# A change to a kernel

A Trainium2 kernel in raw Bass. Each change is traced through the code before it is run; then its result is given, and at the end why.

## The inputs

From the reference program:

~~~python
D_MODEL = 1024
BATCH = 1
SEQ = 512
DEPTH = 1
CHUNK = 64
HEAD_DIM = 64
H_SB = 8
H_CH = 8
W_SB = H_SB * HEAD_DIM
W_CH = H_CH * HEAD_DIM
MIX_WIDTH = W_SB + W_CH
LOOKBACK = 8
BAND = (LOOKBACK + 1) * CHUNK
REL_CLIP = 128
Q_BLOCK = 128
D_FF = 2816
PLE_DIM = 256
EPS = 1e-6
NEG_INF = -1e30
DEPTH_2 = 4
N_MIXERS = 4
CONV_WIDTH = 1024
CONV_K = 3
FOX_HEADS = 8
FOX_HEAD_DIM = 128
FOX_WIDTH = FOX_HEADS * FOX_HEAD_DIM
GDN_HEADS = 8
GDN_HEAD_DIM = 128
GDN_WIDTH = GDN_HEADS * GDN_HEAD_DIM
GDN_CONV_K = 4
GDN_CHUNK = 64
SWA_HEADS = 16
SWA_KV_HEADS = 4
SWA_GROUP = SWA_HEADS // SWA_KV_HEADS
SWA_HEAD_DIM = 64
SWA_WIDTH = SWA_HEADS * SWA_HEAD_DIM
SWA_KV_WIDTH = SWA_KV_HEADS * SWA_HEAD_DIM
WINDOW = 128
ROPE_THETA = 10000.0
N_CONV_LAYERS = (DEPTH_2 + 3) // 4
N_FOX_LAYERS = (DEPTH_2 + 2) // 4
N_GDN_LAYERS = (DEPTH_2 + 1) // 4
N_SWA_LAYERS = DEPTH_2 // 4
_drawn_inputs = setup_inputs
def setup_inputs(seed=0):
    out = dict(first_inputs(seed))
    for name, value in second_inputs(seed + 1).items():
        if name != "x":
            out[name + "_2"] = value
    return out
def setup_inputs(seed=0):
    import zlib
    import numpy as np
    out = dict(_drawn_inputs(seed))
    spreads = {}
    factors = {'rel_bias': 6.57, 'g_ffn2_post': 3.311, 'swa_sinks_2': 30.22}
    for name, (base, spread) in spreads.items():
        noise = np.random.default_rng([zlib.crc32(name.encode()), seed]).standard_normal(out[name].shape)
        drawn = base * np.exp(spread * noise) if base else spread * noise
        out[name] = __import__('jax').numpy.asarray(drawn.astype(out[name].dtype))
    for name, factor in factors.items():
        out[name] = (out[name] * factor).astype(out[name].dtype)
    return out
~~~

## The kernel

This version passes the check below. Parts that the changes do not touch are left out, as marked.

~~~python
from contextlib import ExitStack
import numpy as np
import concourse.bass as bass
from concourse import mybir
F32 = mybir.dt.float32
F32R = mybir.dt.float32r
I32 = mybir.dt.int32
ALU = mybir.AluOpType
ACT = mybir.ActivationFunctionType
P = 128
SEQ = 512
D = 1024
DB = D // P
TB = SEQ // P
# ... lines 15 to 17 left out
DOWN = -(-FB // WB)
PLE = 256
EPS = 1e-6
NEG = -1e30
REL = 128
HD = 64
H8 = 8
RAW = 4
SPLIT = 4
# ... lines 27 to 29 left out
def kernel_program(nc, I, out):
    top = ExitStack()
    with top:
        def sem(name):
            return top.enter_context(nc.semaphore(name))
        def sb(name, shape, dt=F32, ctx=top):
            return ctx.enter_context(nc.sbuf_tensor(name, shape, dt))
# ... lines 37 to 54 left out
        def mix_block(k):
            group, part = k // 3, k % 3
# ... lines 57 to 142 left out
        F = sb("F", [P, DB, SEQ])
# ... lines 144 to 146 left out
        acc = sb("acc", [P, SEQ])
        sq = sb("sq", [P, 2, SEQ])
        rcol = sb("rms_col", [P, TB])
        rstd = sb("rstd", [P, SEQ])
        ident = sb("ident", [P, P])
        ones = sb("ones", [P, P])
        vA = sb("vA", [P, P])
        vB = sb("vB", [P, 97])
        half = sb("half", [P, 2, DB])
        banks8 = top.enter_context(nc.psum_tensor("ps", [P, 8, SEQ], F32))
        ps = [banks8[:, b, :] for b in range(8)]
# ... lines 158 to 208 left out
        def split_lo(dve, name, i, j, ahead=HEAD):
# ... lines 210 to 215 left out
            nc.vector.tensor_tensor(wl[s][:, 0:kb, :], raw[r][:, 0:kb, :], wh[s][:, 0:kb, :].bitcast(F32),
                                    ALU.subtract).then_inc(lo_done, 1)
# ... lines 218 to 240 left out
            pe.matmul(o, wh[s][:, kb, :], x_lo, start=False, stop=False)
            return pe.matmul(o, wl[s][:, kb, :], x_hi, start=False, stop=stop)
        xs_hi, xs_lo = sem("x_hi_done"), sem("x_lo_done")
        h_new, h_pool = sem("h_new"), sem("h_new_pool")
        f_scaled = sem("f_scaled")
        sq_done, acc_done = sem("sq_done"), sem("acc_done")
# ... lines 247 to 253 stand in the diff
                for t in range(TB):
                    m = pe.matmul(ps[STAT][:, q * TB + t:q * TB + t + 1], src[:, t * P:t * P + P], ones[:, 0:1],
                                  start=True, stop=True)
                m.then_inc(stat_mm, 1)
        def inverse_dve(dve, at, width):
            dve.wait_ge(stat_mm, 2 * at + 2)
            nc.vector.tensor_scalar(rcol[:, :], ps[STAT][:, 0:TB], 1.0 / width, EPS, ALU.mult, ALU.add).then_inc(ms_done, 1)
            dve.wait_ge(ms_done, 2 * at + 1)
            nc.vector.scalar_tensor_tensor(out=rcol[:, :], in0=ps[STAT][:, TB:2 * TB], scalar=1.0 / width, in1=rcol[:, :],
                                           op0=ALU.mult, op1=ALU.add).then_inc(ms_done, 1)
# ... lines 264 to 268 left out
        def spread_pe(pe, at):
            pe.wait_ge(root_done, at + 1)
            for t in range(TB):
                m = pe.transpose(ps[STAT][:, t * P:t * P + P], rcol[:, t:t + 1].broadcast_to([P, P]), ident[:, :])
            m.then_inc(spread, 1)
        def rstd_dve(dve, at):
            n["rstd"] += 1
            dve.wait_ge(spread, at + 1)
            nc.vector.tensor_copy(rstd[:, :], ps[STAT][:, :]).then_inc(rstd_done, 1)
        class Prologue:
            def __init__(self, gain=None, update=None, squares=True):
                self.gain, self.update, self.squares = gain, update, squares
                self.x0, self.h0, self.fs0 = n["x"], n["h"], n["fs"]
                self.sq0, self.acc0, self.stat0 = n["sq"], n["acc"], n["stat"]
                n["x"] += DB
                if update is not None:
                    self.root = n["stat"] - 1
                    n["h"] += DB // 2
                    n["fs"] += DB
                if squares:
                    n["sq"] += DB
                    n["acc"] += DB - 1
                self.sums = (n["acc"], n["sq"])
            def act(self, act, after=()):
                after = dict(after)
                for b in range(DB):
# ... lines 295 to 299 left out
                    nc.scalar.activation(xh[:, b, :], h[:, b, :], ACT.Copy, scale=g).then_inc(xs_hi, 1)
                    if self.squares:
                        if b >= 2:
                            act.wait_ge(acc_done, self.acc0 + b - 1)
                        nc.scalar.activation(sq[:, b % 2, :], h[:, b, :], ACT.Square).then_inc(sq_done, 1)
            def dve(self, dve, after=()):
                after = dict(after)
                for b in range(DB):
                    if b in after:
                        after[b](dve)
                    if self.update is not None:
                        if b == 0:
                            dve.wait_ge(spread, self.root + 1)
                        nc.vector.scalar_tensor_tensor(out=F[:, b, :], in0=F[:, b, :], scalar=self.update[:, b:b + 1],
                                                       in1=ps[STAT][:, :], op0=ALU.mult, op1=ALU.mult).then_inc(f_scaled, 1)
                        if b % 2 == 0:
                            dve.wait_ge(f_scaled, self.fs0 + b + 1)
                            nc.vector.tensor_tensor(h[:, b, :], F[:, b, :], h[:, b, :], ALU.add).then_inc(h_new, 1)
# ... lines 318 to 324 left out
            def low(self, dve, b):
                dve.wait_ge(xs_hi, self.x0 + b + 1)
                if self.gain is None:
                    nc.vector.tensor_tensor(xl[:, b, :], h[:, b, :], xh[:, b, :].bitcast(F32),
                                            ALU.subtract).then_inc(xs_lo, 1)
# ... lines 330 to 339 left out
            def add(self, pool, b):
                pool.wait_ge(f_scaled, self.fs0 + b + 1)
                nc.gpsimd.tensor_tensor(h[:, b, :], F[:, b, :], h[:, b, :], ALU.add).then_inc(h_pool, 1)
        def sum_squares(pool, sq0, acc0, add=None):
# ... lines 344 to 352 left out
        def head_mm(pe, tiles, t, b, x_ready, x_hi, x_lo):
# ... lines 354 to 359 left out
            for g in tiles:
                last = pe.matmul(ps[g][:, :], wh[(t + g) % SPLIT][:, b, :], x_lo[:, b, :], start=False, stop=b == DB - 1)
# ... lines 362 to 372 left out
        def pe_tiles(pe, name, x_hi, x_lo, ev0, x_ready=None, parts=1, sums=None, at=None,
                     beside=None, loop_end=None, x_pe=None, amid=None, bank_of=None, x_at=None):
            def body(i, j):
                r, s, kb, t, got = tile_at(name, i, j, 0)
                o, bank, part = output_of(i, j, parts)
# ... lines 378 to 398 left out
                for b in range(kb):
# ... lines 400 to 404 left out
                    last = mm3(pe, ps[bank][:, :], s, b, x_hi[:, xb, :], x_lo[:, xb, :],
# ... lines 406 to 419 left out
            n["ev"] += tiles_of[name]
# ... lines 421 to 521 left out
        with boot:
# ... lines 523 to 528 left out
            with nc.Block() as block:
# ... lines 530 to 543 left out
                def _(pool):
# ... lines 545 to 547 left out
                    nc.gpsimd.affine_select(out=ident[:, :], in_=ident[:, :], compare_op=ALU.not_equal, fill=1.0,
                                            base=0, pattern=[[-1, P]], channel_multiplier=1).then_inc(const, 1)
# ... lines 550 to 651 left out
        def down_bank(i, j):
            o, bank, part = output_of(i, j, DOWN)
            return 4 + o if o < 2 else bank
        def post_out(block, name, x_hi, x_lo, parts=1, x=None, x_at=None):
# ... lines 656 to 670 left out
            def _(act):
                if x_act is not None:
                    x_act(act)
                def body(i, j):
                    split_hi(act, name, i, j)
                    o, bank, part = output_of(i, j, parts)
# ... lines 677 to 767 left out
        def final(sums):
            with ExitStack() as c:
# ... lines 770 to 778 left out
                with nc.Block() as block:
# ... lines 780 to 803 left out
                    def _(act):
                        for b in range(0, DB, 2):
                            nc.scalar.activation(fo[:, b, :], h[:, b, :], ACT.Copy, scale=g[:, b:b + 1]).then_inc(g_act, 1)
                        root_act(act, st)
                        act.wait_ge(root_done, st + 1)
                        for q in range(1, 2 * TB, 2):
                            act.wait_ge(ft, q + 1)
                            nc.scalar.activation(place(q), ps[q % STAT][:, :], ACT.Copy, scale=rcol[:, q % TB:q % TB + 1]).then_inc(e_act, 1)
# ... lines 812 to 825 left out
        def token_turn(v_of, blocks, dst, v_ready, bank=4):
            lots = [(t, g) for g in range(-(-blocks // 4)) for t in range(TB)]
            q00 = n["lots"]
            n["lots"] += len(lots)
            def pe_part(pe, q0=0, q1=len(lots)):
                for q in range(q0, q1):
                    t, g = lots[q]
                    if q == 0 or lots[q - 1][1] != g:
# ... lines 834 to 840 left out
            def dve_part(dve, q0=0, q1=len(lots)):
                for q in range(q0, q1):
                    t, g = lots[q]
                    w = (min(4 * g + 4, blocks) - 4 * g) * P
                    dve.wait_ge(turned, q00 + q + 1)
                    nc.vector.tensor_copy(dst[:, t, g * 4 * P:g * 4 * P + w], ps[bank + q % 2][:, 0:w]).then_inc(taken, 1)
            return pe_part, dve_part
        (scored, z_done, nm_done, p_done, ri_done, p_scaled, t_done, pt_done, pv_done, o_taken) = (
            sem(f"att_{x}") for x in ("scored", "z", "negmax", "exp", "inv", "scaled", "turned", "pt", "pv", "otaken"))
        e_sink, z_silu = sem("att_sink"), sem("swa_silu")
        def softmax_steps(name, units, groups, room, ctx, banks=((0, 1, 2), (3, 4), (5, 6))):
# ... lines 852 to 867 stand in the diff
                    u, d = s, units[s]
                    if u >= len(SC):
                        pe.wait_ge(z_done, B + u - len(SC) + 1)
                    o = ps[SC[u % len(SC)]][:, 0:d["klen"]]
                    pe.matmul(o, d["q"], d["k"], start=True, stop=True).then_inc(scored, 1)
                if 2 <= s < U + 2:
                    u, d = s - 2, units[s - 2]
                    pe.wait_ge(p_scaled, B + u + 1)
                    if u >= 2:
                        pe.wait_ge(pt_done, B + u - 1)
                    for x in range(d["klen"] // P):
                        m = pe.transpose(ps[TR[u % 2]][:, x * P:x * P + P], Z[:, u % 4, x * P:x * P + P], ident[:, :])
                    m.then_inc(t_done, 1)
                if 3 <= s < U + 3:
                    u, d = s - 3, units[s - 3]
                    g = group_of[u]
                    pe.wait_ge(pt_done, B + u + 1)
                    if g >= len(PV):
                        pe.wait_ge(o_taken, BG + g - len(PV) + 1)
                    o = ps[PV[g % len(PV)]][d["po"]:d["po"] + d["m"], d["oc"]:d["oc"] + P]
                    nk = d["klen"] // P
# ... lines 889 to 891 left out
            def dve_step(dve, s):
                if s - 4 in last_of:
                    g = last_of[s - 4]
                    dve.wait_ge(pv_done, B + s - 3)
                    nc.vector.tensor_copy(groups[g][1], groups[g][2](ps[PV[g % len(PV)]])).then_inc(o_taken, 1)
                if s < U:
                    u, d = s, units[s]
                    dve.wait_ge(scored, B + u + 1)
                    if "mask_ready" in d:
                        dve.wait_ge(*d["mask_ready"])
# ... lines 902 to 911 stand in the diff
                    den = cols[:, RS, u:u + 1]
                    nc.vector.reciprocal(cols[:, RI, u:u + 1], den).then_inc(ri_done, 1)
                    dve.wait_ge(ri_done, B + u + 1)
                    nc.vector.tensor_scalar(Z[:, u % 4, 0:d["klen"]], Z[:, u % 4, 0:d["klen"]], cols[:, RI, u:u + 1],
                                            None, ALU.mult).then_inc(p_scaled, 1)
# ... lines 917 to 925 stand in the diff
                    act.wait_ge(t_done, B + u + 1)
                    if u >= 2:
                        act.wait_ge(pv_done, B + u - 1)
                    nc.scalar.activation(PT[:, u % 2, 0:d["klen"]], ps[TR[u % 2]][:, 0:d["klen"]],
                                         ACT.Copy).then_inc(pt_done, 1)
            return pe_step, dve_step, act_step
        def softmax_attention(name, units, groups, room, ctx, pe_first=None, act_first=None):
            pe_step, dve_step, act_step = softmax_steps(name, units, groups, room, ctx)
            U = len(units)
            def pe_part(pe):
                for s in range(U + 3):
# ... lines 937 to 939 left out
            def dve_part(dve):
                for s in range(U + 5):
                    dve_step(dve, s)
            def act_part(act):
                for s in range(U + 2):
                    if act_first is not None:
                        act_first(act, s)
                    act_step(act, s)
            return pe_part, dve_part, act_part
        def pair_steps(name, pairs, groups, Z, PT, ctx, banks, pack=False, sink=None):
            N, R = len(pairs), Z.shape[1]
# ... lines 951 to 958 stand in the diff
            extra = 0 if sink is None else 1
            deep = 2 if pack else 1
            def zbuf(u, h, more=0):
                return Z[:, u % R, h, 0:pairs[u]["klen"] + more]
            def two(row, u):
                return cols[:, row, 2 * u:2 * u + 2]
# ... lines 965 to 970 left out
            def pe_step(pe, s):
                if s < N:
                    d = pairs[s]
                    if s:
                        pe.wait_ge(z_done, B + 2 * s)
                    for h in range(2):
                        pe.matmul(ps[SC[h]][:, 0:d["klen"]], d["q"][h], d["k"][h], start=True, stop=True).then_inc(scored, 1)
                if 2 <= s < N + 2:
                    u, d = s - 2, pairs[s - 2]
                    pe.wait_ge(p_scaled, B + 2 * u + 2)
                    if u >= deep:
                        pe.wait_ge(pt_done, B + 2 * (u - deep) + 2)
                    for h in range(2):
                        for x in range(d["klen"] // P):
                            m = pe.transpose(turned_out(u, h, x), zbuf(u, h)[:, x * P:x * P + P], ident[:, :])
                        m.then_inc(t_done, 1)
                if 3 <= s < N + 3:
                    u, d = s - 3, pairs[s - 3]
                    pe.wait_ge(pt_done, B + 2 * u + 2)
                    if first_of.get(u):
                        pe.wait_ge(o_taken, BG + first_of[u])
                    nk = d["klen"] // P
# ... lines 993 to 998 left out
            def dve_step(dve, s):
                if s - 4 in last_of:
                    g = last_of[s - 4]
                    dve.wait_ge(pv_done, B + 2 * (s - 4) + 2)
                    nc.vector.tensor_copy(groups[g][1], ps[PV][:, :]).then_inc(o_taken, 1)
                if s < N:
                    d = pairs[s]
                    if "mask_ready" in d:
                        dve.wait_ge(*d["mask_ready"])
                    if s >= R:
                        dve.wait_ge(t_done, B + 2 * (s - R) + 2)
                    for h in range(2):
                        dve.wait_ge(scored, B + 2 * s + h + 1)
                        nc.vector.tensor_tensor_reduce(zbuf(s, h), ps[SC[h]][:, 0:d["klen"]], d["mask"][h], 1.0, NEG,
                                                       ALU.add, ALU.max, cols[:, MX, 2 * s + h:2 * s + h + 1]).then_inc(z_done, 1)
                    dve.wait_ge(z_done, B + 2 * s + 2)
                    if sink is None:
                        nc.vector.tensor_scalar(two(NM, s), two(MX, s), -1.0, None, ALU.mult).then_inc(nm_done, 2)
                    else:
                        nc.vector.scalar_tensor_tensor(out=two(NM, s), in0=two(MX, s), scalar=-1.0, in1=sink[1](s),
                                                       op0=ALU.mult, op1=ALU.min).then_inc(nm_done, 2)
                if 1 <= s < N + 1:
                    u = s - 1
                    dve.wait_ge(p_done, B + 2 * u + 2)
                    nc.vector.reciprocal(two(RI, u), two(RS, u)).then_inc(ri_done, 2)
            def pool_step(pool, s):
                if sink is not None and s < N:
                    if s >= R:
                        pool.wait_ge(t_done, B + 2 * (s - R) + 2)
                    k = pairs[s]["klen"]
                    nc.gpsimd.tensor_copy(Z[:, s % R, :, k:k + 1].rearrange("p h o -> p (h o)"), sink[0](s)).then_inc(e_sink, 1)
                if 1 <= s < N + 1:
                    u = s - 1
                    pool.wait_ge(ri_done, B + 2 * u + 2)
                    for h in range(2):
                        z = zbuf(u, h)
# ... lines 1035 to 1041 stand in the diff
                        z = zbuf(s, h, extra)
                        nc.scalar.activation(z, z, ACT.Exp, bias=cols[:, NM, 2 * s + h:2 * s + h + 1],
                                             accum_out=cols[:, RS, 2 * s + h:2 * s + h + 1]).then_inc(p_done, 1)
                if 2 <= s < N + 2:
                    u, d = s - 2, pairs[s - 2]
                    if u >= deep:
                        act.wait_ge(pv_done, B + 2 * (u - deep) + 2)
                    if pack:
                        act.wait_ge(t_done, B + 2 * u + 2)
                        nc.scalar.activation(PT[:, u % 2, :, 0:d["klen"]],
                                             ps[TR[u % 2]].rearrange("p (h k) -> p h k", h=2)[:, :, 0:d["klen"]],
                                             ACT.Copy).then_inc(pt_done, 2)
                        return
                    for h in range(2):
                        act.wait_ge(t_done, B + 2 * u + h + 1)
                        nc.scalar.activation(PT[:, 0, h, 0:d["klen"]], ps[TR[h]][:, 0:d["klen"]], ACT.Copy).then_inc(pt_done, 1)
            return pe_step, dve_step, pool_step, act_step
        with ExitStack() as c:
# ... lines 1060 to 1063 left out
            bias = sb("bias", [P, H8, SEQ], ctx=c)
# ... lines 1065 to 1074 left out
            (n_sq, n_sum, n_mm, n_ms, n_inv, n_rt, n_sp, n_rs, n_f) = (sem(f"mixnorm_{x}") for x in (
                "sq", "sum", "mm", "ms", "inv", "root", "spread", "rstd", "f"))
# ... lines 1077 to 1079 left out
            ev_mix = n["ev"]
# ... lines 1081 to 1158 left out
            def sb_pool(pool, s):
                if s < SU:
# ... lines 1161 to 1163 left out
                    nc.gpsimd.affine_select(out=v, in_=v, compare_op=ALU.is_gt, fill=0.0, base=0,
                                            pattern=[[0, 2], [1, P]], channel_multiplier=-1).then_inc(sp_d, 1)
                if 1 <= s < SU + 1:
# ... lines 1167 to 1169 left out
                    nc.gpsimd.affine_select(out=v, in_=v, compare_op=ALU.is_gt, fill=0.0, base=0,
                                            pattern=[[0, 2], [1, P]], channel_multiplier=-1).then_inc(a_d, 1)
            pairs, groups = [], []
            for pair in range(4):
                slot = (4 + pair) % 3
                for qb in range(TB):
                    klen = (qb + 1) * P
                    d = dict(klen=klen, oc=qb * P,
                             q=[qk[HD * r:HD * r + HD, slot, 0, qb * P:qb * P + P] for r in range(2)],
                             k=[qk[HD * r:HD * r + HD, slot, 1, 0:klen] for r in range(2)],
                             mask=[bias[:, 2 * pair + r, SEQ - klen:SEQ] for r in range(2)],
# ... lines 1181 to 1257 left out
            def mix_evac(dve, i, j, ev0):
                k = 4 * i + j
                group, part = k // 3, k % 3
# ... lines 1261 to 1292 left out
            def pool_tail(pool):
                nc.gpsimd.memset(nones, -1.0).then_inc(sbc, 1)
                pool.wait_ge(sbc, 1)
                nc.gpsimd.affine_select(out=ntri, in_=nones, compare_op=ALU.is_ge, fill=0.0,
                                        base=0, pattern=[[-1, P]], channel_multiplier=1).then_inc(sbc, 1)
# ... lines 1298 to 1348 left out
            def x_act(act):
                act.wait_ge(n_inv, 1)
                nc.scalar.activation(rc2, rc2, ACT.Sqrt).then_inc(n_rt, 1)
                for b in range(DB):
                    act.wait_ge(n_f, b + 1)
                    nc.scalar.activation(xh[:, b, :], F[:, b, :], ACT.Copy,
                                         scale=vA[:, col["g_out_sb"] + b:col["g_out_sb"] + b + 1]).then_inc(xs_hi, 1)
# ... lines 1356 to 1363 left out
        with ExitStack() as c:
# ... lines 1365 to 1376 left out
            with nc.Block() as block:
# ... lines 1378 to 1424 left out
                def _(pe):
# ... lines 1426 to 1430 left out
                    def body(i, j):
# ... lines 1432 to 1446 left out
                        for b in range(kb):
                            last = mm3(pe, ps[j][:, :], s, b, a[:, b, :], b_[:, b, :], b == 0, b == kb - 1)
# ... lines 1449 to 1452 left out
        with ExitStack() as c:
# ... lines 1454 to 1466 left out
            with nc.Block() as block:
# ... lines 1468 to 1487 left out
                def _(dve):
                    pro.dve(dve)
                    dve.wait_ge(cz, 2)
                    def body(i, j):
                        split_lo(dve, name, i, j)
                        if isinstance(i, int) and i == 0 and j == 0:
                            inverse_dve(dve, st, D)
                            rstd_dve(dve, st)
                            dve.wait_ge(rstd_done, n["rstd"])
                        dve.wait_ge(tile_done, i * 4 + (t0 + j + 1))
                        if j == 0:
                            nc.vector.tensor_tensor(br[:, 0, :], ps[j][:, :], rstd[:, :], ALU.mult).then_inc(evac, 1)
                        elif j == 1:
                            nc.vector.tensor_tensor(br[:, 1, :], ps[j][:, :], rstd[:, :], ALU.mult).then_inc(evac, 1)
                            dve.wait_ge(evac, i * 4 + (ev0 + 2))
                            nc.vector.tensor_tensor(br[:, 1, :], br[:, 1, :], rstd[:, :], ALU.mult).then_inc(cr, 1)
                        elif j == 2:
# ... lines 1505 to 1509 left out
                            nc.vector.scalar_tensor_tensor(out=y[:, 1, :], in0=cv[:, 0, 1:SEQ + 1], scalar=vA[:, bass.ds(i + (wcol + DB), 1)],
                                                           in1=y[:, 0, :], op0=ALU.mult, op1=ALU.add).then_inc(yd, 1)
                            dve.wait_ge(yd, i * 4 + 2)
                            nc.vector.scalar_tensor_tensor(out=y[:, 0, :], in0=cv[:, 0, 2:SEQ + 2], scalar=vA[:, bass.ds(i + (wcol + 2 * DB), 1)],
                                                           in1=y[:, 1, :], op0=ALU.mult, op1=ALU.add).then_inc(yd, 1)
                            dve.wait_ge(yd, i * 4 + 3)
                            nc.vector.tensor_tensor(y[:, 1, :], y[:, 0, :], br[:, 0, :], ALU.mult).then_inc(yd, 1)
                        else:
                            nc.vector.tensor_tensor(zs[:, 0, :], ps[j][:, :], rstd[:, :], ALU.mult).then_inc(zd, 1)
# ... lines 1519 to 1522 left out
                    steps(dve, name, body)
                @block.tensor
                def _(pe):
                    pe_tiles(pe, name, xh, xl, ev0, x_ready=pro.x0, sums=pro.sums, at=st)
            sums = resid_out("conv_out", *split_x(lambda b: yall[:, b, :]))
# ... lines 1528 to 1536 stand in the diff
            turn = token_turn(lambda b: qkv[:, 16 + b, :], 8, vt, lambda b: (evac, ev0 + 16 + b + 1))
# ... lines 1538 to 1548 stand in the diff
                else:
                    behind = 1 if isinstance(i, int) and 4 * i + j > 28 else 0
                    nc.vector.tensor_tensor(qkv[:, bass.ds(i * 4 + j - behind, 1), :], ps[j][:, :].rearrange("p (o q) -> p o q", o=1),
                                            rstd[:, :].rearrange("p (o q) -> p o q", o=1), ALU.mult).then_inc(evac, 1)
            def pe_beside(pe, k):
# ... lines 1554 to 1560 stand in the diff
                if 28 <= k < 32:
                    turn[1](dve, 2 * (k - 28), 2 * (k - 28) + 2)
# ... lines 1563 to 1584 stand in the diff
            def silu_z(act, b0, b1):
                z = qkv[:, b0:b1, :]
                act.wait_ge(evac, ev0 + b1 + (b1 > 28))
                nc.scalar.activation(z, z, ACT.Silu)
            def act_beside(act, k):
                if k == 28:
                    silu_z(act, 24, 28)
                if k == 29:
                    act.wait_ge(fd, 1)
                    nc.scalar.activation(fl[:, 1, :], fl[:, 0, :], ACT.Abs).then_inc(fd, 1)
                    act.wait_ge(fd, 2)
                    nc.scalar.activation(fl[:, 1, :], fl[:, 1, :], ACT.Exp, scale=-1.0).then_inc(fd, 1)
                    act.wait_ge(fd, 3)
                    nc.scalar.activation(fl[:, 1, :], fl[:, 1, :], ACT.Ln, bias=1.0).then_inc(fd, 1)
                if k >= 31:
                    silu_z(act, 28 + 2 * (k - 31), 30 + 2 * (k - 31))
                    for hd in (2 * (k - 31), 2 * (k - 31) + 1):
                        copy_decay(act, hd)
            in_proj("fox_in", vA[:, col["norm_w_2"] + DB:col["norm_w_2"] + 2 * DB], None, sums=sums,
# ... lines 1604 to 1628 stand in the diff
                    @block.gpsimd
                    def _(pool):
                        for u, (half, qb, hd) in enumerate(order):
                            w = (qb + 1) * P
                            pool.wait_ge(decay_in, hd + 1)
# ... lines 1634 to 1640 stand in the diff
                    @block.vector
                    def _(dve):
                        dve_p(dve)
                    @block.scalar
                    def _(act):
                        act_p(act)
            sums = resid_out("fox_out", *gate_x(lambda b: qkv[:, 24 + b, :]))
        with ExitStack() as c:
            G = sb("gdn_qkvz", [P, 4 * DB, SEQ], ctx=c)
            X = sb("gdn_slots", [P, 16, SEQ], ctx=c)
            BG = sb("gdn_bg", [2 * H8, SEQ], ctx=c)
# ... lines 1652 to 1659 left out
            (a_in, g_turned, g_ax, g_beta, g_soft, g_al, g_sq, g_ss, g_nrm, g_root, dve_link) = (
                sem(f"gdn_{x}") for x in ("ain", "turned", "ax", "beta", "soft", "al",
                                          "sq", "ss", "nrm", "root", "dvelink"))
# ... lines 1663 to 1665 left out
            ev0 = n["ev"]
# ... lines 1667 to 1680 left out
            tt = F[:, :, :].rearrange("p m (t q) -> p (m t) q", t=TB)
# ... lines 1682 to 1694 left out
            def kn(m):
                return sq[:, m % 2, :]
            def lt(m):
                return F[:, m, :]
# ... lines 1699 to 1748 left out
            def g_act(act, i, j, ev0_):
# ... lines 1750 to 1769 left out
                if cv is not None:
                    act.wait_ge(evac, ev0_ + k + 1)
                    act.wait_ge(c_const, 2)
                    nc.scalar.activation(G[:, gblk(cv), :], ub[cv % 2][:, 0:SEQ], ACT.Copy,
                                         scale=vB[:, gblk(cv):gblk(cv) + 1]).then_inc(c_first, 1)
# ... lines 1775 to 1796 left out
            def pool_all(pool):
                for s in range(2):
                    nc.gpsimd.memset(ub[s][:, 0:K - 1], 0.0).then_inc(c_const, 1)
                nc.gpsimd.affine_select(out=triu[:, :], in_=ones[:, :], compare_op=ALU.is_ge, fill=0.0, base=0,
                                        pattern=[[1, P]], channel_multiplier=-1).then_inc(c_const, 1)
# ... lines 1802 to 1805 left out
                for s in range(H8 + 2):
# ... lines 1807 to 1811 left out
                    if s >= 2:
# ... lines 1813 to 1818 left out
                        nc.gpsimd.affine_select(out=q, in_=q, compare_op=ALU.is_ge, fill=0.0, base=0,
                                                pattern=[[0, TB], [1, P]], channel_multiplier=-1).then_inc(qkt_m, 1)
# ... lines 1821 to 2058 left out
            def substitute(dve, j0, j1):
                for j in range(j0, j1):
                    low = B5 - 1 - j
                    part = acc[:, 0:low * (j + 1)].rearrange("p (i c) -> p i c", c=j + 1)
# ... lines 2063 to 2226 left out
            def x_dve(dve):
# ... lines 2228 to 2237 left out
                for s in range(H8 + 3):
# ... lines 2239 to 2242 left out
                    if 2 <= s < H8 + 2:
                        hd = s - 2
# ... lines 2245 to 2247 left out
                    if s >= 3:
                        hd = s - 3
# ... lines 2250 to 2262 left out
        with ExitStack() as c:
# ... lines 2264 to 2266 left out
            mask = sb("swa_mask", [P, 2 * P], ctx=c)
# ... lines 2268 to 2272 left out
            with ExitStack() as c2:
# ... lines 2274 to 2291 left out
                pairs, groups = [], []
                for b in range(DB):
                    for qb in range(TB):
                        k0 = max(qb - 1, 0)
                        klen = (qb + 1 - k0) * P
                        pairs.append(dict(
                            klen=klen, oc=qb * P, mask=[mask[:, 2 * P - klen:2 * P]] * 2,
# ... lines 2299 to 2338 left out
                def dve_do(dve, kind, x):
                    if kind == "r":
# ... lines 2341 to 2344 left out
                        scale = HD ** -0.5 if x >= 2 else 1.0
# ... lines 2346 to 2379 left out
                def pool_tail(pool):
# ... lines 2381 to 2384 left out
                    nc.gpsimd.affine_select(out=r4[:, :, 0, :], in_=r4[:, :, 0, :], compare_op=ALU.not_equal, fill=-1.0, base=-32,
                                            pattern=[[-64, 2], [-1, 32]], channel_multiplier=1).then_inc(w_con, 1)
                    nc.gpsimd.affine_select(out=r4[:, :, 1, :], in_=r4[:, :, 1, :], compare_op=ALU.not_equal, fill=1.0, base=0,
                                            pattern=[[-64, 2], [-1, 32]], channel_multiplier=1).then_inc(w_con, 1)
                    nc.gpsimd.affine_select(out=mask[:, :], in_=mask[:, :], compare_op=ALU.is_gt, fill=NEG, base=0,
                                            pattern=[[1, 2 * P]], channel_multiplier=-1).then_inc(w_con, 1)
                    pool.wait_ge(w_con, 5)
                    nc.gpsimd.affine_select(out=mask[:, :], in_=mask[:, :], compare_op=ALU.is_ge, fill=NEG, base=P,
                                            pattern=[[-1, 2 * P]], channel_multiplier=1).then_inc(w_con, 1)
# ... lines 2394 to 2465 left out
def kernel(**inputs):
# ... lines 2467 to 2475 left out
    half = HD // 2
# ... lines 2477 to 2482 left out
~~~

## The check

Each version is built for the chip and then run in the instruction-level simulator with its race detector on. The run must end, and the outputs must be finite and agree with the reference within bounds. A version can fail by a data race, a semaphore race, a deadlock, NaN or inf, wrong values, a read of memory that it has not written, or a refusal by the build. The simulator fills memory that was never written with NaN and refuses most reads of bytes that still belong to an earlier tile. The race detector takes semaphore waits and drains, with what follows from them, as order. Queue order serves between TensorE's matmuls and transposes, except in the row-tile case below; on another engine it does not order a compute instruction's write after an earlier compute instruction's read, whatever the distance. It also counts as data races, when nothing orders them, two engines on one PSUM bank and 32-partition quadrant, reads included; two matmuls from different row tiles of one tiling mode into one bank and quadrant; and two Pool instructions in which different Q7 cores both read or both write the same 16 partitions, the cores being counted from each operand's start partition. A wait on an engine's compute instruction covers its earlier compute instructions. Most reads of SBUF or PSUM bytes last written under another tensor's name are refused, padding included.

## Change 1, to the kernel above

~~~diff
--- before.py
+++ after.py
@@ -247,7 +247,7 @@
         stat_mm, ms_done, inv_done, root_done = sem("stat_mm"), sem("ms_done"), sem("inv_done"), sem("root_done")
         spread, rstd_done = sem("rstd_spread"), sem("rstd_done")
         evac = sem("psum_evacuated")
-        n = dict(x=0, h=0, fs=0, sq=0, acc=0, stat=0, ev=0, units=0, groups=0, lots=0, ffn=0, rstd=0)
+        n = dict(x=0, h=0, fs=0, sq=0, acc=0, stat=0, ev=0, units=0, groups=0, lots=0, ffn=0, rstd=0, maxima=0)
         def sums_pe(pe, acc_at, sq_at):
             for q, src in enumerate((acc[:, :], sq[:, 1, :])):
                 pe.wait_ge(*((acc_done, acc_at) if q == 0 else (sq_done, sq_at)))
@@ -852,16 +852,12 @@
             U = len(units)
             Z, PT = room[:, 0:4, :], room[:, 4:6, :]
             SC, TR, PV = banks
-            cols = sb(f"{name}_cols", [P, 4, U], ctx=ctx)
-            MX, NM, RS, RI = range(4)
+            cols = sb(f"{name}_cols", [P, 3, U], ctx=ctx)
+            NM, RS, RI = range(3)
             B, BG = n["units"], n["groups"]
             n["units"] += U
             n["groups"] += len(groups)
-            group_of, start = {}, 0
-            for g, (last, _, _) in enumerate(groups):
-                for u in range(start, last + 1):
-                    group_of[u] = g
-                start = last + 1
+            group_of = {u: d["group"] for u, d in enumerate(units)}
             last_of = {last: g for g, (last, _, _) in enumerate(groups)}
             def pe_step(pe, s):
                 if s < U:
@@ -902,10 +898,7 @@
                     if u >= 4:
                         dve.wait_ge(t_done, B + u - 3)
                     nc.vector.tensor_tensor_reduce(Z[:, u % 4, 0:d["klen"]], ps[SC[u % len(SC)]][:, 0:d["klen"]], d["mask"],
-                                                   1.0, NEG, ALU.add, ALU.max, cols[:, MX, u:u + 1]).then_inc(z_done, 1)
-                    dve.wait_ge(z_done, B + u + 1)
-                    nc.vector.tensor_scalar(cols[:, NM, u:u + 1], cols[:, MX, u:u + 1], -1.0, None,
-                                            ALU.mult).then_inc(nm_done, 1)
+                                                   1.0, -NEG, ALU.add, ALU.min, cols[:, NM, u:u + 1]).then_inc(z_done, 1)
                 if 1 <= s < U + 1:
                     u, d = s - 1, units[s - 1]
                     dve.wait_ge(p_done, B + u + 1)
@@ -917,9 +910,9 @@
             def act_step(act, s):
                 if s < U:
                     u, d = s, units[s]
-                    act.wait_ge(nm_done, B + u + 1)
+                    act.wait_ge(z_done, B + u + 1)
                     z = Z[:, u % 4, 0:d["klen"]]
-                    nc.scalar.activation(z, z, ACT.Exp, bias=cols[:, NM, u:u + 1],
+                    nc.scalar.activation(z, z, ACT.Exp, bias=cols[:, NM, u:u + 1], scale=-1.0,
                                          accum_out=cols[:, RS, u:u + 1]).then_inc(p_done, 1)
                 if 2 <= s < U + 2:
                     u, d = s - 2, units[s - 2]
@@ -951,8 +944,9 @@
             SC, TR, PV = banks
             cols = sb(f"{name}_cols", [P, 4, 2 * N], ctx=ctx)
             MX, NM, RS, RI = range(4)
-            B, BG = n["units"], n["groups"]
+            B, BG, BN = n["units"], n["groups"], n["maxima"]
             n["units"] += 2 * N
+            n["maxima"] += 2 * N
             n["groups"] += len(groups)
             last_of = {last: g for g, (last, _) in enumerate(groups)}
             first_of = {(groups[g - 1][0] + 1 if g else 0): g for g in range(len(groups))}
@@ -1035,7 +1029,7 @@
                         nc.gpsimd.tensor_scalar(z, z, cols[:, RI, 2 * u + h:2 * u + h + 1], None, ALU.mult).then_inc(p_scaled, 1)
             def act_step(act, s):
                 if s < N:
-                    act.wait_ge(nm_done, B + 2 * s + 2)
+                    act.wait_ge(nm_done, BN + 2 * s + 2)
                     if sink is not None:
                         act.wait_ge(e_sink, s + 1)
                     for h in range(2):
@@ -1528,9 +1522,11 @@
         with ExitStack() as c:
             qkv = sb("fox_qkvz", [P, 4 * DB, SEQ], ctx=c)
             vt = sb("fox_v", [P, TB, D], ctx=c)
-            fl = sb("fox_f", [H8, 4, SEQ], ctx=c)
+            fl = sb("fox_f", [H8, 3, SEQ], ctx=c)
             bf = sb("fox_bf", [H8, 1], ctx=c)
-            nsel = sb("fox_nsel", [H8, H8, P], ctx=c)
+            LO = 32
+            nsel = sb("fox_nsel", [LO + H8, H8, P], F32R, ctx=c)
+            fhl = sb("fox_f_parts", [LO + H8, SEQ], F32R, ctx=c)
             decay = sb("fox_decay", [P, 4, SEQ], ctx=c)
             f_in, fsel, fd, decay_mm, decay_in, bias_in = (sem(f"fox_{x}") for x in ("bf", "sel", "f", "rows", "decay", "bias"))
             ev0 = n["ev"]
@@ -1538,11 +1534,15 @@
             def sp_tail(sp):
                 sp.dma_start(bf[:, :], I["fox_b_f_2"].rearrange("a h -> h a")).then_inc(f_in, 16)
             def pool_tail(pool):
-                nc.gpsimd.memset(nsel[:, :, :], 0.0).then_inc(fsel, 1)
-                nc.gpsimd.memset(fl[:, 3, :], 1.0).then_inc(fsel, 1)
-                pool.wait_ge(fsel, 1)
-                nc.gpsimd.affine_select(out=nsel[:, :, :], in_=nsel[:, :, :], compare_op=ALU.not_equal, fill=-1.0, base=0,
-                                        pattern=[[-1, H8], [0, P]], channel_multiplier=1).then_inc(fsel, 1)
+                nc.gpsimd.memset(nsel[:, :, :].bitcast(F32), 0.0).then_inc(fsel, 1)
+                nc.gpsimd.memset(fhl[:, :].bitcast(F32), 0.0).then_inc(fsel, 1)
+                pool.wait_ge(fsel, 2)
+                for part in range(2):
+                    if part:
+                        pool.wait_ge(fsel, 3)
+                    nc.gpsimd.affine_select(out=nsel[:, :, :], in_=nsel[:, :, :].bitcast(F32),
+                                            compare_op=ALU.not_equal, fill=1.0, base=-LO * part,
+                                            pattern=[[-1, H8], [0, P]], channel_multiplier=1).then_inc(fsel, 1)
             def f_evac(dve, i, j, ev0_):
                 if isinstance(i, int) and 4 * i + j == 28:
                     nc.vector.tensor_tensor(fl[:, 0, :], ps[0][0:H8, :], rstd[0:H8, :], ALU.mult).then_inc(evac, 1)
@@ -1554,7 +1554,7 @@
                 if 28 <= k < 32:
                     turn[0](pe, 2 * (k - 28), 2 * (k - 28) + 2)
                 if k >= 31:
-                    pe.wait_ge(fd, 6)
+                    pe.wait_ge(fd, 9)
                     for hd in (2 * (k - 31), 2 * (k - 31) + 1):
                         spread_decay(pe, hd)
             def dve_beside(dve, k):
@@ -1563,22 +1563,28 @@
                 if k in (28, 31):
                     q = qkv[:, 4 * (k > 28):4 * (k > 28) + 4, :]
                     dve.wait_ge(evac, ev0 + 8)
-                    nc.vector.tensor_scalar(q, q, P ** -0.5, None, ALU.mult)
+                    nc.vector.tensor_scalar(q, q, -(P ** -0.5), None, ALU.mult)
                 if k == 29:
                     dve.wait_ge(f_in, 16)
                     dve.wait_ge(evac, ev0 + 29)
                     nc.vector.tensor_scalar(fl[:, 0, :], fl[:, 0, :], bf[:, 0:1], None, ALU.add).then_inc(fd, 1)
                 if k == 30:
-                    dve.wait_ge(fsel, 3)
+                    dve.wait_ge(fsel, 4)
                     dve.wait_ge(fd, 4)
                     nc.vector.scalar_tensor_tensor(out=fl[:, 2, :], in0=fl[:, 0, :], scalar=0.0, in1=fl[:, 1, :],
                                                    op0=ALU.min, op1=ALU.subtract).then_inc(fd, 1)
                     dve.wait_ge(fd, 5)
-                    nc.vector.tensor_tensor_scan(fl[:, 0, :], fl[:, 3, :], fl[:, 2, :], 0.0, ALU.mult, ALU.add).then_inc(fd, 1)
+                    nc.vector.tensor_tensor_scan(fl[:, 0, :], ones[0:H8, 0:1].broadcast_to([H8, SEQ]), fl[:, 2, :], 0.0, ALU.mult, ALU.add).then_inc(fd, 1)
+                    dve.wait_ge(fd, 6)
+                    nc.vector.tensor_copy(fhl[0:H8, :], fl[:, 0, :]).then_inc(fd, 1)
+                    dve.wait_ge(fd, 7)
+                    nc.vector.tensor_tensor(fl[:, 1, :], fl[:, 0, :], fhl[0:H8, :].bitcast(F32), ALU.subtract).then_inc(fd, 1)
+                    dve.wait_ge(fd, 8)
+                    nc.vector.tensor_copy(fhl[LO:LO + H8, :], fl[:, 1, :]).then_inc(fd, 1)
             def spread_decay(pe, hd):
                 if hd >= 2:
                     pe.wait_ge(decay_in, hd - 1 if hd < 5 else hd)
-                pe.matmul(ps[7 if hd > 3 else 6 + hd % 2][:, :], nsel[:, hd, :], fl[:, 0, :], start=True, stop=True).then_inc(decay_mm, 1)
+                pe.matmul(ps[7 if hd > 3 else 6 + hd % 2][:, :], nsel[:, hd, :], fhl[:, :], start=True, stop=True).then_inc(decay_mm, 1)
             def copy_decay(act, hd):
                 act.wait_ge(decay_mm, hd + 1)
                 nc.scalar.activation(decay[:, hd % 4, :], ps[7 if hd > 3 else 6 + hd % 2][:, :], ACT.Copy).then_inc(decay_in, 1)
@@ -1604,25 +1610,26 @@
                     tails=dict(sp=sp_tail, pool=pool_tail), beside=dict(pe=pe_beside, dve=dve_beside, act=act_beside),
                     evac_dve=f_evac, loop_end=7)
             with ExitStack() as c2:
-                order = [(half, qb, hd) for half in range(2) for qb in range(TB) for hd in range(4 * half, 4 * half + 4)]
+                order = [(half, qb, 4 * half + x) for half in range(2) for two in ((3, 0), (2, 1)) for x in range(4) for qb in two]
+                done_order = [(half, qb) for half in range(2) for qb in (3, 0, 2, 1)]
                 bias_slot = [qkv[:, 22 + x, :] for x in range(2)]
                 units = []
                 for u, (half, qb, hd) in enumerate(order):
                     klen = (qb + 1) * P
                     units.append(dict(
                         q=qkv[:, hd, qb * P:qb * P + P], k=qkv[:, 8 + hd, 0:klen], klen=klen,
-                        mask=bias_slot[u % 2][:, 0:klen], mask_ready=(bias_in, u + 1), po=0, m=P,
+                        mask=bias_slot[u % 2][:, 0:klen], mask_ready=(bias_in, u + 1), po=0, m=P, group=done_order.index((half, qb)),
                         oc=(hd % 4) * P, v=[vt[:, x, hd * P:hd * P + P] for x in range(qb + 1)]))
-                second = {4 * TB + x - 2: 4 + x for x in range(4)}
+                second = {4 * TB + 2 * x - 4: 4 + x for x in range(4)}
                 def spread_second(pe, s):
                     if s in second:
                         spread_decay(pe, second[s])
                 def copy_second(act, s):
                     if s in second:
-                        act.wait_ge(bias_in, s + 2)
+                        act.wait_ge(bias_in, s - 2)
                         copy_decay(act, second[s])
-                groups = [(4 * g + 3, F[:, 4 * (g // TB):4 * (g // TB) + 4, (g % TB) * P:(g % TB) * P + P],
-                           lambda b: b[:, :].rearrange("p (a q) -> p a q", a=4)) for g in range(2 * TB)]
+                groups = [(order.index((half, qb, 4 * half + 3)), F[:, 4 * half:4 * half + 4, qb * P:qb * P + P],
+                           lambda b: b[:, :].rearrange("p (a q) -> p a q", a=4)) for half, qb in done_order]
                 u_fox = n["units"]
                 pe_p, dve_p, act_p = softmax_attention("fox", units, groups, qkv[:, 16:22, :], c2, spread_second, copy_second)
                 with nc.Block() as block:
@@ -1634,7 +1641,7 @@
                             if u >= 2:
                                 pool.wait_ge(z_done, u_fox + u - 1)
                             nc.gpsimd.affine_select(out=bias_slot[u % 2][:, 0:w], in_=decay[:, hd % 4, 0:w], compare_op=ALU.is_ge,
-                                                    fill=NEG, base=qb * P, pattern=[[-1, w]], channel_multiplier=1).then_inc(bias_in, 1)
+                                                    fill=-NEG, base=qb * P, pattern=[[-1, w]], channel_multiplier=1).then_inc(bias_in, 1)
                     @block.tensor
                     def _(pe):
                         pe_p(pe)
~~~

### Trace

1. Hunks in order.
   - `n` gains `maxima`.
   - `softmax_steps`: `cols` shrinks to 3 rows, `group_of` reads `d["group"]`, the max becomes a min with start `-NEG`, and the `nm_done` stage goes. ACT waits on `z_done` and uses `scale=-1.0`.
   - `pair_steps`: `nm_done` is counted from `BN`.
   - Fox buffers: `fl` has 3 rows, `nsel` is [40, 8, 128] F32R, `fhl` is [40, 512] F32R.
   - `pool_tail`: two memsets and two selects on `fsel`.
   - `pe_beside` waits `fd` 9. `dve_beside` negates the q scale, takes a broadcast `ones` for the scan, and adds three instructions on `fd`.
   - `spread_decay` reads `fhl`.
   - Block two: new `order`, `done_order`, `group`, `second`, wait `s - 2`, `groups`, and `fill=-NEG`.

2. Count of `nm_done`. The fox path no longer increments it; `pair_steps` adds 2 per pair in both sink branches. For the first caller `BN` is 0. For the SWA caller `BN` is 2N of every earlier `pair_steps` call, exactly the increments made. DVE at pair s brings it to BN + 2s + 2, the value ACT awaits. `z_done`, `p_done` and the other per-unit semaphores still rest on `B`, and fox still increments those once a unit; `o_taken` rests on `BG`. The counts close.

3. Sign algebra. q is multiplied by `-(P ** -0.5)`, so PSUM holds -s. The selector fill is now 1.0, so decay is +F_k where it was -F_k. Z holds -s + F_k, the negative of the old value. Masked entries get +1e30. `ALU.min` from 1e30 gives -(max of the old z), which is the old NM. Exp computes exp(-Z + NM) = exp(z - max), and masked entries give exp(-1e30 + NM) = 0. Both q halves are negated, since the same line runs at k = 28 (blocks 0 to 3) and k = 31 (blocks 4 to 7). The values agree.

4. Does the removed `dve.wait_ge(z_done, B + u + 1)` order something else? It stood before the read of MX, which is gone. The next DVE work is reciprocal and scaling of unit u-1, behind `p_done` B+u. ACT raised that after its Exp, which waited for `z_done` B+u. The reduce for unit u overwrites slot u % 4 after `t_done` B+u-3, the transposes of unit u-4, which themselves followed `p_scaled`. ACT reads NM and Z after `z_done` B+u+1, raised by the instruction that writes both. Closed.

5. New unit order. Half 0: (3,h0),(0,h0),(3,h1),(0,h1)... units 0 to 7, then qb 2 and 1 alternating in units 8 to 15. `done_order` gives groups 0,1 for qb 3,0 and 2,3 for qb 2,1. Last units are 6, 7, 14, 15, 22, 23, 30, 31. With PV = (5, 6), group 0 is in bank 5 and group 1 in bank 6. Units alternate between banks, and each unit's matmuls go out together, so no two accumulations are open in one bank. The hidden lines 889 to 891 hold the start flags and are unchanged.

6. Does PE overwrite a PV bank being read? Unit 8 (g = 2) waits `o_taken` BG+1, and unit 9 (g = 3) waits BG+2. DVE copies group 0 at s = 10 after `pv_done` B+7 (unit 6) and group 1 at s = 11 after B+8. Bank 5 gets no write between unit 6 and unit 8; unit 7 goes to bank 6. Unit 16 (g = 4) waits BG+3, group 2's copy at s = 18. The last copy is s = 35, inside range(U + 5) = 37. No bank conflict.

7. Can these waits form a cycle? PE step 11 (unit 8) needs the first act of DVE step 10, which needs PE step 9. PE step 12 needs DVE step 11's first act, which needs PE step 10 and the end of DVE step 10. That end needs `p_done` for unit 9, so ACT step 9, whose turned copy needs PE step 9. All point backwards.

8. Decay slots. Head x of half 0 is last read by Pool at unit 9 + 2x, after which `bias_in` is 10 + 2x. `second` is {12: 4, 14: 5, 16: 6, 18: 7}, and ACT waits `bias_in` s-2 = 10, 12, 14, 16. Exactly the reader's count; an earlier select is covered by the same wait. Pool's unit 16 + 2x waits `decay_in` 5 + x, supplied at ACT step 12 + 2x. Pool for unit 15 needs only `z_done` 14, so ACT step 18 can proceed. No cycle.

9. Bank 7. PE writes head 4 at s = 12 with `decay_in` ≥ 3, while head 3's copy is the fourth. That copy was in the previous block, ahead of other work. Does anything nearer order it? PE's step 0..11 waits include `pt_done` from ACT, and ACT's copies preceded these, so a wait on that later ACT instruction covers it. Head 5 at s = 14 waits `decay_in` 5, and so on. Fine.

10. Bias slots: unit u writes slot u % 2 after `z_done` u_fox+u-1, the reduce of unit u-2. Closed.

11. `fsel`: memsets give 1 and 2, selects 3 and 4. Pool waits 2 before the first and 3 before the second, so the second's read of the first's output is ordered. Value p - h fills at p = h; value p - 32 - h fills at p = 32 + h. Rows 8 to 31 and 40 onward: the former are zero in both operands, the latter do not exist. DVE waits `fsel` 4 before touching `fhl`, so the memset precedes both copies.

12. `fd`: add 1, Abs 2, Exp 3, Ln 4, subtract 5, scan 6, copy 7, subtract 8, copy 9. Each new instruction waits for its predecessor. `fl[:, 1, :]` is rewritten after `fd` 7, and its last reader is `fd` 5. PE waits 9, and through DVE's `fsel` 4 wait also has `nsel`. No other line reads `fl[:, 3, :]`.

13. Operand legality. The matmul has K = 40 from partition 0, both operands F32R, N = 512, one bank. Starts 0 and 32 are quadrant starts. `tensor_tensor` inputs `fl[:, 0, :]` and `fhl[0:H8]` share quadrant 0, as do `ones[0:H8]` and `fl` in the scan. Does the wider K alter row tiles? All spreads start at row 0, and reuses of a bank sit behind `decay_in` or, for head 4, behind the waits of step 9. `affine_select` writes F32R from an F32 view; values are 0 and 1. `fhl` rows 8 to 31 come from a memset through an F32 view, zeros in any rounding. The Trainium skill does not say whether a builder check objects to that.

14. Precision: hi plus lo with an exact 1.0 restores the cumulative sum nearly fully, like the x splits. Space: `fl` falls 2 KiB, `fhl` adds 2 KiB, `nsel` is unchanged and `cols` shrinks, so there is no growth.

15. Weighing. The remaining risks are a hidden `softmax_steps` caller without `group`, and the F32R forms on Pool. No fault appears in the printed lines. The riskiest new access is the ACT overwrite of decay slots in the new order, closed by `act.wait_ge(bias_in, s - 2)`, which equals 10 + 2x. The forecast is that the version passes.

Verdict before the run: it passes the check (chance of passing: 82 in 100).

### Result

The version passed the check. It also gave the right result on a Trainium2 chip.

## Why change 1 passed

A near version deadlocked:

~~~text
DeadlockException: Deadlock detected!
simulate(): machine quiescent with 23 timeline(s) still parked — deadlock:
  Core 0: DVE waits for ACT, ACT waits for DVE.
  The program has branches, so an instruction said to be still to come may never run.
  Core 0: DVE is stuck at I-15289 (EventSemaphore, just before kernel.py:1016): att_exp (Sem141) is 64 and must be >= 66. ACT I-14904 (Activation, kernel.py:10
~~~

From that version to this one:

~~~diff
--- before.py
+++ after.py
@@ -248,5 +248,5 @@
         spread, rstd_done = sem("rstd_spread"), sem("rstd_done")
         evac = sem("psum_evacuated")
-        n = dict(x=0, h=0, fs=0, sq=0, acc=0, stat=0, ev=0, units=0, groups=0, lots=0, ffn=0, rstd=0)
+        n = dict(x=0, h=0, fs=0, sq=0, acc=0, stat=0, ev=0, units=0, groups=0, lots=0, ffn=0, rstd=0, maxima=0)
         def sums_pe(pe, acc_at, sq_at):
             for q, src in enumerate((acc[:, :], sq[:, 1, :])):
@@ -945,6 +945,7 @@
             cols = sb(f"{name}_cols", [P, 4, 2 * N], ctx=ctx)
             MX, NM, RS, RI = range(4)
-            B, BG = n["units"], n["groups"]
+            B, BG, BN = n["units"], n["groups"], n["maxima"]
             n["units"] += 2 * N
+            n["maxima"] += 2 * N
             n["groups"] += len(groups)
             last_of = {last: g for g, (last, _) in enumerate(groups)}
@@ -1029,5 +1030,5 @@
             def act_step(act, s):
                 if s < N:
-                    act.wait_ge(nm_done, B + 2 * s + 2)
+                    act.wait_ge(nm_done, BN + 2 * s + 2)
                     if sink is not None:
                         act.wait_ge(e_sink, s + 1)
~~~

The change removes fox attention's only `nm_done` increments but keeps its `n["units"] += U`. The later SWA softmax uses `pair_steps` on the same semaphores, so one base no longer fits all of them. The line that keeps it right is `act.wait_ge(nm_done, BN + 2 * s + 2)`, with `n["maxima"] += 2 * N` counted only where `nm_done` is raised.

Numbers: the first attention has 4 × 4 = 16 pairs, giving 32 increments. Fox has 32 units and adds none. At SWA, `B` is 64 and `BN` is 32. DVE's pair 0 brings `nm_done` to 34, which is what ACT awaits.

The near version waits for `B + 2 * s + 2` = 66. DVE reaches only 36 after pair 1, then stops at `dve.wait_ge(p_done, B + 2 * u + 2)` with u = 0. That matches the message: att_exp is 64 and must be >= 66. ACT's half of the cycle is likely this `nm_done` wait, since the message is cut before naming ACT's semaphore.

The rule comes from the code: the base of a cumulative wait target must not count increments that are never made on that semaphore.

The sign flip holds because `-(P ** -0.5)`, `fill=1.0`, `-NEG`, `ALU.min` and `scale=-1.0` change together.

The trace in hindsight. The forecast was right. Step 2 decided it: it separates `nm_done` from the semaphores that fox still raises, and notes that `BN` equals the increments made. Recounted and agreeing: last units 6, 7, 14, 15, 22, 23, 30, 31; `bias_in` 10 + 2x against `s - 2`; `fsel` 4; `fd` 9.

Step 5 left the start flags to left-out lines. Step 13 left the F32R forms of memset and `affine_select` on Pool open, and step 15 a hidden caller of `softmax_steps` without `group`. The build, the simulator pass and the right result on the chip settle these for this kernel. Step 2 gave no numbers for the bases at SWA; they are 64 and 32.

To carry over. When a change drops one stage's increments on a semaphore shared by several code paths, recompute the base of every later wait on it. A shared unit counter serves only semaphores that every path still raises the same number of times per unit.
